# A change to a kernel

A Trainium2 kernel in Tile. Each change is traced through the code before it is run; then its result is given, and at the end why.

## The inputs

From the reference program:

~~~python
D_MODEL = 1024
BATCH = 1
SEQ = 256
DEPTH = 1
ATT_Q_HEADS = 8
ATT_KV_HEADS = 2
ATT_HEAD_DIM = 64
WINDOW = 128
ATT_BLOCK = 128
GLA_HEADS = 4
GLA_DK = 64
GLA_DV = 128
GLA_GATE_RANK = 16
GLA_GATE_NORMALIZER = 16.0
GLA_CHUNK = 64
N_EXPERTS = 32
TOP_K = 4
D_EXPERT = 1024
SWIGLU_LIMIT = 7.0
SWIGLU_ALPHA = 1.702
MOE_BLOCK = 128
NORM_EPS = 1e-6
ATT_WIDTH = ATT_Q_HEADS * ATT_HEAD_DIM
ATT_KV_WIDTH = ATT_KV_HEADS * ATT_HEAD_DIM
GLA_K_WIDTH = GLA_HEADS * GLA_DK
GLA_V_WIDTH = GLA_HEADS * GLA_DV
MIX_WIDTH = ATT_WIDTH + GLA_V_WIDTH
IN_SPLITS = (ATT_WIDTH, ATT_KV_WIDTH, ATT_KV_WIDTH, GLA_K_WIDTH, GLA_K_WIDTH, GLA_V_WIDTH, GLA_V_WIDTH, GLA_GATE_RANK)
IN_WIDTH = 2 * ATT_WIDTH + 2 * ATT_KV_WIDTH + 2 * GLA_K_WIDTH + 2 * GLA_V_WIDTH + GLA_GATE_RANK - ATT_WIDTH
HEAD_DIM = 64
NSA_HEADS = 4
NSA_W = NSA_HEADS * HEAD_DIM
NSA_CMP_LEN = 32
NSA_CMP_STRIDE = 16
NSA_CMP_HIDDEN = 256
NSA_SEL_BLOCK = 64
NSA_TOPN = 16
NSA_WINDOW = 512
MOBA_HEADS = 4
BIG = 1e9
def setup_inputs(seed=0):
    out = dict(first_inputs(seed))
    for name, value in second_inputs(seed + 1).items():
        if name != "x":
            out[name + "_2"] = value
    for name, value in third_inputs(seed + 2).items():
        if name != "x":
            out[name + "_3"] = value
    return out
def setup_inputs(seed=0):
    import zlib
    import numpy as np
    out = dict(_drawn_inputs(seed))
    spreads = {}
    factors = {'g_post_mix': 2.821,
     'g_post_ffn': 5.619,
     'sinks': 3.042,
     'b_mlp1': 4.62,
     'b_mlp2': 5.574,
     'c_3': 8.0,
     'w_ada_3': 8.0,
     'b_ada_3': 8.0,
     'norm1_3': 8.0,
     'norm2_3': 8.0,
     'w_in_3': 8.0,
     'w_ret_o_3': 8.0,
     'q_norm_3': 8.0,
     'kv_norm_3': 8.0,
     'w_uq_3': 8.0,
     'w_ukv_3': 8.0,
     'w_mla_o_3': 8.0,
     'w_out_3': 8.0,
     'w_grp_3': 8.0,
     'b_grp_3': 64.0,
     'w_exp_3': 8.0,
     'b_exp_3': 64.0,
     'w1_3': 8.0,
     'w3_3': 8.0,
     'w2_3': 8.0,
     'final_norm_3': 7.933}
    for name, (base, spread) in spreads.items():
        noise = np.random.default_rng([zlib.crc32(name.encode()), seed]).standard_normal(out[name].shape)
        drawn = base * np.exp(spread * noise) if base else spread * noise
        out[name] = __import__('jax').numpy.asarray(drawn.astype(out[name].dtype))
    for name, factor in factors.items():
        out[name] = (out[name] * factor).astype(out[name].dtype)
    return out
~~~

## The kernel

This version passes the check below. Parts that the changes do not touch are left out, as marked.

~~~python
import itertools
import math
from contextlib import ExitStack, contextmanager
import numpy as np
import concourse.bass as bass
import concourse.tile as tile
from concourse import mybir
F32 = mybir.dt.float32
F32R = mybir.dt.float32r
I32 = mybir.dt.int32
U32 = mybir.dt.uint32
AF = mybir.ActivationFunctionType
ALU = mybir.AluOpType
AX = mybir.AxisListType
PSUM = bass.MemoryType.PSUM
# ... lines 16 to 18 left out
P = 128
T = 256
D = 1024
KD = 8
# ... lines 23 to 31 left out
        self.ring.add(ctx.enter_context(tc.tile_pool(name="ring", bufs=RING)), RING)
# ... lines 33 to 49 left out
        self.before = self.cload("before", [P, P], pool)
# ... lines 51 to 92 left out
    def bank(self, use="x"):
        return self.ps[use].tile([P, 512], F32, tag="b", name="bank")
# ... lines 95 to 142 left out
    def add(self, pool, bufs, turn=False):
# ... lines 144 to 173 left out
    K, N = w.shape
# ... lines 175 to 199 left out
def consts1():
    o = {"ident": np.eye(P, dtype=np.float32)}
# ... lines 202 to 222 left out
    def __init__(self, K, c, w, b, pool=None):
        nc = K.nc
        pool = pool or K.const
        self.K, self.w = K, w
# ... lines 227 to 232 left out
    def tile(self, n, pe):
        K, nc = self.K, self.K.nc
        wv = K.wtile(K.a[self.w][n]).rearrange("p (k n) -> p k n", k=KD)
        if pe:
            ps = K.bank()[:, :256]
            for k in range(KD):
                self.dot(ps, wv, k)
            return n, True, ps
        acc = self.pool.tile([P, 256], F32, tag="acc", name="acc")
        nc.vector.tensor_scalar(acc, wv[:, 0], self.c[:, 0:1], None, op0=ALU.mult)
        for k in range(1, KD):
            nc.vector.scalar_tensor_tensor(acc, wv[:, k], self.c[:, k:k + 1], acc, op0=ALU.mult, op1=ALU.add)
        return n, False, acc
# ... lines 246 to 254 left out
    def columns(self, n, quarters, acc, kept=False):
        K, nc = self.K, self.K.nc
# ... lines 257 to 260 left out
        ps = K.bank()
# ... lines 262 to 276 left out
    def tiles(self, ns, pe=False):
# ... lines 278 to 290 left out
        self.w, self.ps, self.acc = [], [], []
# ... lines 292 to 294 left out
        K = self.ad.K
# ... lines 296 to 310 left out
    ps = K.bank()[:, :T]
# ... lines 312 to 314 left out
def fold(K, sq, nk):
    for k in range(2, nk, 2):
        K.nc.vector.tensor_add(sq[:, 0:2], sq[:, 0:2], sq[:, k:k + 2])
def rstd_rows(K, pool, sq, nk, width, eps):
    nc = K.nc
    if nk > 3:
        fold(K, sq, nk)
        nk = 2
    ps = rstd_sum(K, sq, nk)
    r = pool.tile([P, T], F32, tag="rstd", name="rstd")
    nc.scalar.activation(out=r, in_=ps, func=AF.Sqrt, scale=1.0 / width, bias=K.eps(eps))
    nc.vector.reciprocal(r, r)
    return r
def mm_fm(K, out, w, j, x, first=True, last=True):
# ... lines 329 to 343 left out
def mm_tm(K, out, w, c, x, t, k0=0, first=True, last=True):
# ... lines 345 to 353 left out
        K.nc.tensor.matmul(out, lhsT(k), rhs(k), start=k == 0, stop=k == KD - 1)
def square_rows(K, pool, x, nk=KD):
    sq = pool.tile([P, nk, T], F32, tag="sq", name="sq")
    for k in range(0, nk, 2):
        K.nc.scalar.activation(out=sq[:, k:k + 2], in_=x[:, k:k + 2], func=AF.Square)
    return sq
def to_split(K, pool, x, shape, tag, step=2):
# ... lines 361 to 368 left out
class Sums:
    def __init__(self, K, pool, keep=None, tag="lat"):
        self.K = K
# ... lines 372 to 375 left out
        self.ps = [self.K.bank("u" if "u" in self.K.ps else "x")[:, 0:1] for _ in range(2)]
# ... lines 377 to 386 left out
    def rstd(self, eps=1e-6):
        K, nc = self.K, self.K.nc
        for t in range(2):
            nc.scalar.activation(out=self.r[:, t:t + 1], in_=self.ps[t], func=AF.Sqrt, scale=1.0 / D, bias=K.eps(eps))
        nc.vector.reciprocal(self.r, self.r)
    def rows(self):
        K = self.K
        ps = K.bank()[:, :T]
        for t in range(2):
            K.nc.tensor.matmul(ps[:, 128 * t:128 * t + 128], self.r[:, t:t + 1].broadcast_to([P, P]), K.ident,
                               start=True, stop=True)
        return ps
class NormMod:
    def __init__(self, K, pool, x, scale, shift, r, split=True, keep=False):
        self.K, self.pool, self.x, self.scale, self.shift, self.r, self.split = K, pool, x, scale, shift, r, split
# ... lines 402 to 410 left out
    def add(self, k):
        nc, o, b = self.K.nc, self.o[k], self.shift[:, k:k + 1]
        if self.split:
            nc.scalar.activation(out=self.s.h[:, k], in_=o, func=AF.Identity, bias=b)
# ... lines 415 to 417 left out
        elif self.keep:
            nc.scalar.activation(out=o, in_=o, func=AF.Identity, bias=b)
def norm_mod(K, pool, x, scale, shift, eps=1e-6, split=True):
# ... lines 421 to 425 left out
def transpose_to(K, out, x, n=P):
    K.nc.tensor.transpose(out, x, K.ident[:n, :n])
def mix1(K, ad, bm, also, then, man):
# ... lines 429 to 431 left out
    K.ident = K.cload("ident", [P, P], K.perm)
    with ExitStack() as cs:
        pool = cs.enter_context(tc.tile_pool(name="m1", bufs=1))
        tmp = cs.enter_context(tc.tile_pool(name="m1t", bufs=2))
        with tc.manual_schedule(engines=MANUAL):
# ... lines 437 to 440 left out
            fold(K, sq, KD)
# ... lines 442 to 445 left out
            nc.scalar.activation(out=r, in_=ps, func=AF.Sqrt, scale=1.0 / D, bias=K.eps(1e-6))
# ... lines 447 to 486 left out
        def decays():
# ... lines 488 to 497 left out
            for c in range(2):
                nc.scalar.activation(out=z[:, c], in_=psz[:, c], func=AF.Identity, bias=gb[:, c:c + 1])
# ... lines 500 to 502 left out
            nc.scalar.activation(out=e, in_=e, func=AF.Ln, bias=1.0)
# ... lines 504 to 518 left out
        def attention():
# ... lines 520 to 540 left out
            for t in (1, 0):
# ... lines 542 to 563 left out
                for n in range(8):
                    nc.scalar.activation(out=s[:, n, :S], in_=s[:, n, :S], func=AF.Exp, bias=m[:, n:n + 1],
# ... lines 566 to 593 left out
        def linear():
# ... lines 595 to 654 left out
            on = pool.tile([P, 2, 4, P], F32, name="on")
# ... lines 656 to 676 left out
            nc.scalar.activation(out=ss, in_=ss, func=AF.Sqrt, scale=1.0 / 128, bias=K.eps(1e-6))
# ... lines 678 to 725 left out
        sums = Sums(K, pool, K.const, "sq")
# ... lines 727 to 737 left out
class Residual:
    def __init__(self, K, pool, y, eps=1e-6):
        self.K, self.y, self.eps = K, y, eps
        self.ss = pool.tile([P, 2, 2], F32, tag="yss", name="yss")
    def square(self, t, n, junk):
        self.K.nc.scalar.activation(out=junk, in_=self.y[t][n], func=AF.Square, accum_out=self.ss[:, t, n:n + 1])
# ... lines 744 to 749 left out
    def norm(self, pool):
        K, nc, ss = self.K, self.K.nc, self.ss
# ... lines 752 to 754 left out
        nc.scalar.activation(out=rs, in_=rs, func=AF.Sqrt, scale=1.0 / D, bias=K.eps(self.eps))
# ... lines 756 to 767 left out
        self.ps = []
# ... lines 769 to 776 left out
            self.K.nc.vector.scalar_tensor_tensor(x[:, k + j], self.ps[k // 2][:, j], self.s[:, k + j:k + j + 1], x[:, k + j],
                                                  op0=ALU.mult, op1=ALU.add)
E1 = 32
WIDE, NARROW, SLIM = 128, 64, 32
WIDES, NARROWS = 5, 11
CAPS = [NARROW] + [WIDE] * (WIDES - 1) + [NARROW] * NARROWS + [SLIM] * (E1 - WIDES - NARROWS)
GATHER = 2 * WIDE
def grouped():
    w, n, s = (iter([p for p in range(1, E1) if CAPS[p] == c]) for c in (WIDE, NARROW, SLIM))
    out = [(0,)]
    for kinds in [(s, s, s, s)] + [(n, s, w, s), (n, n, s)] * 3 + [(n, s, w, s), (n, s)]:
        out.append(tuple(p for k in kinds for p in [next(k, None)] if p is not None))
    rest = [*w, *n, *s]
    return out + [tuple(rest[i:i + 4]) for i in range(0, len(rest), 4)]
GROUPS = grouped()
EXTRA = 4
def host2(i):
    o = {}
    f = lambda n: np.asarray(i[n])
    o["w_router"] = np.ascontiguousarray(f("w_router")[0].reshape(KD, P, E1).transpose(1, 0, 2)).reshape(P, KD * E1)
    key = E1 - 1 - np.arange(E1) + np.where(np.arange(E1) == 0, 1 << 16, 0)
    p = np.zeros((P, 99), np.float32)
    p[:E1, 0] = f("b_router").reshape(E1)
    p[:, 1:33], p[:, 33] = key, np.tile(key, 4)
    p[:, 34:98] = np.kron(np.eye(2), np.tile(np.eye(32), (2, 1)))
    p[:, 98] = np.arange(P) % 64
    o["route1_p"] = p
    w = f("w_mlp1")[0].reshape(E1, 4, 2, P, 2, 512, 2)
    o["w_mlp1"] = np.ascontiguousarray(w.transpose(0, 4, 1, 3, 2, 6, 5)).reshape(E1 * 8, P, 2048)
    b = f("b_mlp1")[0].reshape(E1, 2, 512, 2)
    o["b_mlp1"] = np.ascontiguousarray(b.transpose(1, 0, 3, 2)).reshape(2 * E1, D)
    w = f("w_mlp2")[0].reshape(E1, 4, 2, P, D)
    o["w_mlp2"] = np.ascontiguousarray(w.transpose(0, 1, 3, 2, 4)).reshape(E1 * 4, P, 2048)
    o["b_mlp2"] = np.ascontiguousarray(f("b_mlp2")[0])
    return o
def consts2():
    o = {}
    o["iota"] = np.tile(np.arange(P, dtype=np.float32), (P, 1))
    o["iota_p"] = np.arange(P, dtype=np.float32).reshape(P, 1)
    o["iota_32"] = (np.arange(P) % 32).astype(np.float32).reshape(P, 1)
    o["before"] = np.triu(np.ones((P, P), np.float32), 1)
    o["iota64"] = (np.arange(P) % 64).astype(np.float32).reshape(P, 1)
    o["sel32"] = np.tile(np.eye(32, dtype=np.float32), (4, 1))
    return o
class Best:
    def __init__(self, K, pool, logits, n, k, room=None):
        nc = K.nc
        self.K, self.pool, self.n, self.k = K, pool, n, k
        v = self.v = pool.tile([P, 2, 8], F32, name="topv")
        ix = pool.tile([P, 2, 8], U32, name="topi")
        for t in range(2):
            nc.vector.max(out=v[:, t], in_=logits[:, t])
            nc.vector.max_index(out=ix[:, t], in_max=v[:, t], in_values=logits[:, t])
        xf = pool.tile([P, 2, k], F32, name="topf")
        nc.vector.tensor_copy(xf, ix[:, :, :k])
        self.oh = pool.tile([P, 2, k, n], F32, name="toph") if room is None else room
        for t in range(2):
            nc.vector.tensor_tensor(self.oh[:, t], K.iota[:, :n].rearrange("p (a n) -> p a n", a=1).broadcast_to([P, k, n]),
                                    xf[:, t].rearrange("p (k a) -> p k a", a=1).broadcast_to([P, k, n]), op=ALU.is_equal)
        self.mask = pool.tile([P, 2, n], F32, name="topm")
        nc.vector.reduce_sum(self.mask, self.oh.rearrange("p t k n -> p t n k"), axis=AX.X)
    def softmax(self):
        nc, k, v = self.K.nc, self.k, self.v
        d = self.pool.tile([P, 2, k], F32, name="smk")
        s = self.pool.tile([P, 2], F32, name="sms")
        nc.vector.tensor_tensor(d, v[:, :, :k], v[:, :, 0:1].broadcast_to([P, 2, k]), op=ALU.subtract)
        for t in range(2):
            nc.scalar.activation(out=d[:, t], in_=d[:, t], func=AF.Exp, accum_out=s[:, t:t + 1])
        nc.vector.reciprocal(s, s)
        for t in range(2):
            nc.vector.tensor_scalar(d[:, t], d[:, t], s[:, t:t + 1], None, op0=ALU.mult)
        return d
    def dense(self, pool, g):
        nc, n, k, oh = self.K.nc, self.n, self.k, self.oh
        for t in range(2):
            nc.vector.tensor_tensor(oh[:, t], oh[:, t], g[:, t].rearrange("p (k a) -> p k a", a=1).broadcast_to([P, k, n]),
                                    op=ALU.mult)
        gd = pool.tile([P, 2, n], F32, name="gates")
        nc.vector.reduce_sum(gd, oh.rearrange("p t k n -> p t n k"), axis=AX.X)
        return gd
# ... lines 857 to 874 stand in the diff
    l = Logits(K, pool, w, b)
    for k in range(KD):
        l.add(hT, k)
    l.columns()
    return l.rows()
def two_parts(K, pool, gd):
    gp = pool.tile([P, *gd.shape[1:], 2], F32R, name="gp")
    K.nc.scalar.copy(gp[:, :, :, 0], gd)
    K.nc.vector.tensor_tensor(gp[:, :, :, 1], gd, gp[:, :, :, 0].bitcast(F32), op=ALU.subtract)
    return gp
class Routes:
    def __init__(self, K, pool, mask, n, between=lambda: None):
        nc = K.nc
        self.K, self.n = K, n
        ps = K.bank()
        nc.tensor.matmul(ps[:, 0:n], K.before, mask[:, 0], start=True, stop=True)
        nc.tensor.matmul(ps[:, n:2 * n], K.ones, mask[:, 0], start=True, stop=False)
        nc.tensor.matmul(ps[:, n:2 * n], K.before, mask[:, 1], start=False, stop=True)
        nc.tensor.matmul(ps[0:1, 64:64 + n], K.ones[:, 0:1], mask[:, 0], start=True, stop=False)
        nc.tensor.matmul(ps[0:1, 64:64 + n], K.ones[:, 0:1], mask[:, 1], start=False, stop=True)
        between()
        self.rank = pool.tile([P, 2, n], F32, name="rank")
        nc.vector.scalar_tensor_tensor(self.rank, mask, -1000.0, ps[:, 0:2 * n].rearrange("p (t n) -> p t n", t=2),
                                       op0=ALU.mult, op1=ALU.add)
        nc.vector.tensor_scalar_add(self.rank, self.rank, 1000.0)
        self.count = pool.tile([1, n], F32, name="count")
        nc.vector.tensor_copy(self.count, ps[0:1, 64:64 + n])
    def rest(self, pool, gd, cap):
        K, nc, n = self.K, self.K.nc, self.n
        self.gd = gd
        ps = K.bank()
        for t in range(2):
            transpose_to(K, ps[:n, 128 * t:128 * t + 128], self.rank[:, t])
            transpose_to(K, ps[:n, 256 + 128 * t:384 + 128 * t], gd[:, t])
        if cap:
            self.gp = two_parts(K, pool, gd)
        self.rankT = pool.tile([n, T], F32R, name="rankT")
        self.gateT = pool.tile([n, T], F32, name="gateT")
        nc.scalar.copy(self.rankT, ps[:n, :T])
        nc.scalar.copy(self.gateT, ps[:n, T:])
    def check(self, pool, cap):
        nc = self.K.nc
        top = pool.tile([1, 1], F32, name="topc")
        nc.vector.tensor_tensor(self.count, self.count, cap, op=ALU.subtract)
        nc.vector.reduce_max(top, self.count, axis=AX.X)
        nc.vector.tensor_scalar(top, top, 0.0, None, op0=ALU.is_gt)
        self.over = pool.tile([1, 1], I32, name="over")
        nc.vector.tensor_copy(self.over, top)
def halves(K, pool):
    K.iota64 = K.cload("iota64", [P, 1], pool)
class Tokens:
    def __init__(self, K, pool, hT):
        self.K, self.hT, self.ps = K, hT, {}
        self.h = pool.tile([P, 2, D], F32R, name="tokh")
        self.l = pool.tile([P, 2, D], F32R, name="tokl")
    def rows(self, q):
        n, t = q // 2, q % 2
        ps = self.ps[q] = self.K.bank()
        for k in range(4):
            transpose_to(self.K, ps[:, 128 * k:128 * k + 128], self.hT[:, 4 * n + k, 128 * t:128 * t + 128])
    def h_of(self, q):
        t, c = q % 2, slice(512 * (q // 2), 512 * (q // 2) + 512)
        self.K.nc.scalar.copy(self.h[:, t, c], self.ps[q])
    def l_of(self, q):
        t, c = q % 2, slice(512 * (q // 2), 512 * (q // 2) + 512)
        self.K.nc.vector.tensor_tensor(self.l[:, t, c], self.ps[q], self.h[:, t, c].bitcast(F32), op=ALU.subtract)
    def split(self, q):
        self.h_of(q)
        self.l_of(q)
def tokens(K, pool, hT):
    tok = Tokens(K, pool, hT)
    for q in range(4):
        tok.rows(q)
        tok.split(q)
    return tok
class Order:
    def __init__(self, K, pool, key):
        n = E1
        self.nc, self.pool = K.nc, pool
        self.mask = pool.tile([P, 2, 4, n], F32, name="mask4")
        self.perm = pool.tile([P, n], F32R, name="perm")
        self.ids = pool.tile([1, n], I32, name="ids")
        self.both = pool.tile([P, 2, 2, n], F32, name="byplace")
# ... lines 958 to 976 left out
        more = tmp.tile([P, 1], F32, bufs=1, name="omore")
        nc.vector.tensor_scalar(cap, pos, float(WIDES), float(WIDE - NARROW), op0=ALU.is_lt, op1=ALU.mult)
        nc.vector.tensor_scalar(more, pos, 0.0, float(NARROW - WIDE), op0=ALU.is_equal, op1=ALU.mult)
        nc.vector.tensor_tensor(cap, cap, more, op=ALU.add)
        nc.vector.tensor_scalar(more, pos, float(WIDES + NARROWS), float(NARROW - SLIM), op0=ALU.is_lt, op1=ALU.mult)
        nc.vector.scalar_tensor_tensor(cap, more, float(SLIM), cap, op0=ALU.add, op1=ALU.add)
# ... lines 983 to 986 left out
        ps = K.bank()
# ... lines 988 to 999 left out
        ps = K.bank()
# ... lines 1001 to 1005 left out
        ps = K.bank()
# ... lines 1007 to 1014 left out
    def caps(self, K, tmp, R, cap):
        nc, n = K.nc, E1
        each = tmp.tile([P, n], F32, bufs=1, name="ocaps")
        nc.vector.tensor_scalar(each[:n], K.ident[:n, :n], cap[:n], None, op0=ALU.mult)
        ps = K.bank()
# ... lines 1020 to 1042 left out
        ps = K.bank()[:, :8 * n].rearrange("p (j n) -> p j n", j=8)
# ... lines 1044 to 1057 left out
    def __init__(self, K, pool, R, ctr, base, cap=None):
# ... lines 1059 to 1065 left out
        row = lambda v: v.rearrange("p (a n) -> p a n", a=1).broadcast_to([P, 2, n])
# ... lines 1067 to 1072 left out
        nc.vector.tensor_tensor(t2, R.rank, row(oh), op=ALU.mult)
        nc.vector.reduce_sum(rank[:, :, 0], t2, axis=AX.X)
        nc.vector.tensor_scalar(rank, rank, off, None, op0=ALU.subtract)
        nc.vector.tensor_tensor(t2, R.gd, row(oh), op=ALU.mult)
        nc.vector.reduce_sum(gate[:, :, 0], t2, axis=AX.X)
        sel = pool.tile([P, 1], F32R, tag="psel", name="psel")
        nc.vector.tensor_scalar(sel, K.iota_32, ctr, None, op0=ALU.is_equal)
# ... lines 1080 to 1088 left out
    at = [sum(caps[:e]) for e in range(len(caps))]
# ... lines 1090 to 1100 left out
        ps = K.bank()[:, :C]
# ... lines 1102 to 1110 left out
    ps = K.bank()
# ... lines 1112 to 1136 left out
        ps = [K.bank() for _ in range(2)]
# ... lines 1138 to 1154 left out
        K.fold32, K.iota64 = rp[:, 34:98], rp[:, 98:99]
# ... lines 1156 to 1176 left out
        K.ring.add(cs.enter_context(tc.tile_pool(name="morering", bufs=EXTRA)), EXTRA)
# ... lines 1178 to 1311 left out
        banks.enter_context(K.banks(x=8))
# ... lines 1313 to 1319 left out
        self.K, self.pool, self.x, self.gs, self.b1, self.cap = K, pool, x, gs, b1, cap
# ... lines 1321 to 1337 left out
    def up(self, half, tiles=(0, 1, 2, 3)):
        K = self.K
# ... lines 1340 to 1345 left out
        K, nc, cap = self.K, self.K.nc, self.cap
# ... lines 1347 to 1372 left out
        K = self.K
# ... lines 1374 to 1396 left out
    for o, ps, v in ((g, u[0], b[0]), (l, u[1], b[1])):
# ... lines 1398 to 1499 left out
    ps = K.bank()
    nc.tensor.matmul(ps[:8, :384], tab, bk, start=True, stop=True)
    row = tmp.tile([8, 384], F32, name="row")
# ... lines 1503 to 1516 left out
        ps = K.bank()
# ... lines 1518 to 1524 left out
class Attend:
    def __init__(self, K, pool, tmp):
        self.K, self.pool, self.tmp = K, pool, tmp
    def probs(self, q, k, bias, out, gate=None):
        K, nc, tmp = self.K, self.K.nc, self.tmp
        nh = 2 * len(q)
        sv = {}
        for t in (1, 0):
# ... lines 1533 to 1541 left out
            for c in range(len(q)):
                for u in range(2):
                    n = 2 * c + u
                    nc.vector.tensor_tensor_reduce(s[:, n], ps[u][:, c, :S], bias(n, S), scale=1.0, scalar=NEG,
                                                   op0=ALU.add, op1=ALU.max, accum_out=m[:, n:n + 1])
            nc.vector.tensor_scalar_mul(m, m, -1.0)
            for n in range(nh):
                nc.scalar.activation(out=s[:, n], in_=s[:, n], func=AF.Exp, bias=m[:, n:n + 1], accum_out=z[:, n:n + 1])
# ... lines 1550 to 1571 left out
def mixers2(K, x, res, bias, mixed, pool, tmp, output):
# ... lines 1573 to 1592 left out
        ps = K.bank().rearrange("p (c t) -> p c t", c=2)
# ... lines 1594 to 1598 left out
        ps = K.bank().rearrange("p (t n) -> p t n", t=2)
# ... lines 1600 to 1602 left out
    def kept(ps, name, scale=1.0):
# ... lines 1604 to 1623 left out
    at = Attend(K, pool, tmp)
    wbias = lambda h0: (lambda n, S: bias[:, h0 + n, 256 - S:])
# ... lines 1626 to 1634 left out
    def hgrn():
# ... lines 1636 to 1711 left out
        nc.scalar.activation(out=hs, in_=hs, func=AF.Sqrt, scale=1.0 / 64, bias=K.eps(1e-6))
# ... lines 1713 to 1717 left out
        ps = K.bank().rearrange("p (c t) -> p c t", c=2)
# ... lines 1719 to 1727 left out
    def compress():
# ... lines 1729 to 1750 left out
        for v in range(2):
# ... lines 1752 to 1762 left out
            for c in range(2):
                for i in range(2):
                    nc.tensor.matmul(ps[:, 16 * c:16 * c + 15], h[:, 128 * c:128 * c + 128], K.ident[:30, 15 * i:15 * i + 15],
                                     start=i == 0, stop=i == 1)
            for c in range(2):
                nc.scalar.activation(out=hid[v][:, c], in_=ps[:, 16 * c:16 * c + 15], func=AF.Gelu_apprx_tanh,
                                     bias=cb1[:, 2 * v + c:2 * v + c + 1])
            yield
        ps = K.bank()
# ... lines 1772 to 1774 left out
        ps = K.bank()
# ... lines 1776 to 1778 left out
    def nsa():
# ... lines 1780 to 1789 left out
        for t, S in ((0, 7), (1, 15)):
# ... lines 1791 to 1799 left out
            for u in range(2):
                nc.vector.tensor_tensor(s[:, u::2], ps[u][:, :32].rearrange("p (c s) -> p c s", c=2)[:, :, :S],
                                        bias[:, u:4:2, 159 - 128 * t::16][:, :, :S], op=ALU.add)
# ... lines 1803 to 1813 left out
        for t, S in ((0, 7), (1, 15)):
# ... lines 1815 to 1839 left out
    def conv():
# ... lines 1841 to 1857 left out
        ps = K.bank().rearrange("p (c t) -> p c t", c=2)
# ... lines 1859 to 1867 left out
        nc.scalar.activation(out=va, in_=va, func=AF.Sqrt, bias=K.eps(1e-5))
        nc.vector.reciprocal(va, va)
        for c in range(2):
            nc.vector.tensor_sub(cv[:, c], cv[:, c], mu)
            nc.vector.scalar_tensor_tensor(cv[:, c], cv[:, c], cp[:, 2 + c:3 + c], va, op0=ALU.mult, op1=ALU.mult)
            nc.scalar.activation(out=cv[:, c], in_=cv[:, c], func=AF.Silu, bias=cp[:, 4 + c:5 + c])
        yield
        ps = K.bank().rearrange("p (c t) -> p c t", c=2)
# ... lines 1876 to 1886 left out
def mix2(K, x, res, bias, ad, man):
    nc, tc, a = K.nc, K.tc, K.a
    ada = ad.steps((1, 0, 4, 3))
    with ExitStack() as cs:
# ... lines 1891 to 1904 left out
        with tc.tile_pool(name="n1", bufs=1) as pool, tc.tile_pool(name="n1t", bufs=2) as tmp:
            mixers2(K, x, res, bias, mixed, pool, tmp, output)
# ... lines 1907 to 1983 left out
        sums = Sums(K, p2, K.const)
# ... lines 1985 to 2002 left out
class LayerNorm:
    def __init__(self, K, pool, x, xn, yb, g, b):
        self.K, self.x, self.xn, self.yb, self.g, self.b = K, x, xn, yb, g, b
# ... lines 2006 to 2008 left out
    def stats(self, t):
        K, nc, xn, mv = self.K, self.K.nc, self.xn, self.mv
# ... lines 2011 to 2016 left out
        nc.scalar.activation(out=r, in_=mv[:, t, 1:2], func=AF.Sqrt, bias=K.eps(1e-5))
# ... lines 2018 to 2024 left out
    def affine(self, k):
        nc, x, g, b, ps = self.K.nc, self.x, self.g, self.b, self.ps[k // 2]
        nc.vector.tensor_scalar(x[:, k], ps[:, 0], g[:, k:k + 1], b[:, k:k + 1], op0=ALU.mult, op1=ALU.add)
        k += 1
        nc.scalar.activation(out=x[:, k], in_=ps[:, 1], func=AF.Identity, scale=g[:, k:k + 1], bias=b[:, k:k + 1])
# ... lines 2030 to 2090 left out
def mix3(K, x, sums, ad, late, g, early, wide, man):
# ... lines 2092 to 2096 left out
    with ExitStack() as cs:
# ... lines 2098 to 2129 left out
        ps = proj(1)
# ... lines 2131 to 2184 left out
        def attention():
            for c in range(0, KD, 4):
                sv = {}
                for t in (1, 0):
# ... lines 2189 to 2204 left out
                    for n in range(4):
                        nc.scalar.activation(out=s[:, n], in_=s[:, n], func=AF.Exp, bias=m[:, n:n + 1],
# ... lines 2207 to 2256 left out
        def head(hd):
# ... lines 2258 to 2285 left out
            nc.scalar.activation(out=rs, in_=mvv[:, :, 1], func=AF.Sqrt, bias=K.eps(1e-6))
# ... lines 2287 to 2334 left out
        sums = Sums(K, cs.enter_context(tc.tile_pool(name="p3s", bufs=1, side="right")))
# ... lines 2336 to 2367 left out
        K.fold32 = rp[:, 33:97]
# ... lines 2369 to 2481 left out
        with K.banks(x=8):
# ... lines 2483 to 2492 left out
        self.K, self.pool = K, pool
# ... lines 2494 to 2508 left out
        nc, pool, K = self.K.nc, self.pool, self.K
# ... lines 2510 to 2548 left out
        ps = K.bank()[:, :ne * cap].rearrange("p (e s) -> p e s", e=ne)
# ... lines 2550 to 2555 left out
    ps = K.bank()
# ... lines 2557 to 2576 left out
        self.K, self.w13, self.w2 = K, w13, w2
# ... lines 2578 to 2589 left out
        K, nc = self.K, self.K.nc
# ... lines 2591 to 2605 left out
        K, w = self.K, 2 * self.cap
        self.ps = K.bank()[:, :2 * w].rearrange("p (c n s) -> p c n s", c=2, n=2)
# ... lines 2608 to 2614 left out
        nc, ps = self.K.nc, self.ps
# ... lines 2616 to 2638 left out
        ps = K.bank().rearrange("p (k t) -> p k t", k=2)
# ... lines 2640 to 2685 left out
def program(tc, a):
    with ExitStack() as ctx:
        K = Kern(ctx, tc, a)
        nc = K.nc
        with K.scope("c3"):
# ... lines 2691 to 2703 left out
            with tc.tile_pool(name="bias", bufs=1) as pool:
                bias = pool.tile([P, 8, T], F32, name="bias")
                nc.gpsimd.dma_start(out=bias, in_=kept)
                sums, late = mix2(K, x, res, bias, ad3, man)
# ... lines 2708 to 2731 left out
~~~

## The check

Each version is built for the chip and then run in the instruction-level simulator with its race detector on. The run must end, and the outputs must be finite and agree with the reference within bounds. A version can fail by a data race, a semaphore race, a deadlock, NaN or inf, wrong values, a read of memory that it has not written, or a refusal by the build. The simulator fills memory that was never written with NaN and refuses most reads of bytes that still belong to an earlier tile. Tile gives a tile its slot at its first write; tiles of one tag take their slots in the order in which the code first writes them, while other ready work may be reordered; a deadlock over slots is found when the kernel is built.

## Change 1, to the kernel above

~~~diff
--- before.py
+++ after.py
@@ -857,18 +857,23 @@
 class Logits:
     def __init__(self, K, pool, w, b):
         self.K, self.pool, self.w, self.b, self.n = K, pool, w, b, w.shape[-1]
-        self.ps = K.bank()[:self.n, :T]
+        self.ps = K.bank()[:, :T]
     def add(self, hT, k):
-        self.K.nc.tensor.matmul(self.ps, self.w[:, k], hT[:, k], start=k == 0, stop=k == KD - 1)
+        r = 64 * (k % 2)
+        self.K.nc.tensor.matmul(self.ps[r:r + self.n], self.w[:, k], hT[:, k], start=k < 2, stop=k >= KD - 2)
     def columns(self):
-        self.lT = self.pool.tile([self.n, T], F32, name="lT")
-        self.K.nc.scalar.activation(out=self.lT, in_=self.ps, func=AF.Identity, bias=self.b)
+        nc, n = self.K.nc, self.n
+        self.lT = self.pool.tile([P, T], F32, name="lT")
+        nc.vector.tensor_copy(self.lT[64:64 + n], self.ps[64:64 + n])
+        nc.scalar.activation(out=self.lT[:n], in_=self.ps[:n], func=AF.Identity, bias=self.b)
     def rows(self):
         K, nc, n = self.K, self.K.nc, self.n
         lg = self.pool.tile([P, 2, n], F32, name="lg")
         ps = K.bank()[:, :2 * n].rearrange("p (t n) -> p t n", t=2)
         for t in range(2):
-            transpose_to(K, ps[:, t], self.lT[:, 128 * t:128 * t + 128], n)
+            for r in (64, 0):
+                s = slice(r, r + n)
+                nc.tensor.matmul(ps[:, t], self.lT[s, 128 * t:128 * t + 128], K.ident[s, s], start=r == 64, stop=r == 0)
         nc.vector.tensor_copy(lg, ps)
         return lg
 def logits(K, pool, hT, w, b):
~~~

### Trace

1. The diff, hunk by hunk.
- `__init__`: `self.ps` grows from `K.bank()[:self.n, :T]` to `[:, :T]`. It is the same bank (tag "b", [128, 512] fp32), now all 128 partitions and 256 columns.
- `add`: chunk k writes `self.ps[r:r + n]` with r = 64·(k % 2). `start=k < 2`, `stop=k >= KD - 2`. This gives two accumulation groups in one bank.
- `columns`: `lT` grows from [n, 256] to [128, 256]. A new VectorE copy moves `ps[64:64+n]` to `lT[64:64+n]`. The ScalarE Identity with bias is cut to `[:n]`.
- `rows`: each transpose becomes two plain matmuls, r = 64 then r = 0, accumulating into `ps[:, t]`, with `K.ident[s, s]` as the moving operand.

2. Value of n. `self.n = w.shape[-1]`. For the first router, `w_router` is laid out [P, KD·E1] with E1 = 32, so n = 32. Other callers of `Logits` are in lines left out, so their n and the dtype of `w` and `hT` cannot be read. The trace runs with n = 32.

3. `add`, by hand, KD = 8.
- k=0: r=0, partitions 0–31, start.
- k=1: r=64, partitions 64–95, start.
- k=2: r=0, accumulate. k=3: r=64, accumulate.
- k=6: r=0, stop. k=7: r=64, stop.

Does the start at k=1 clear the written-bits of the even group? The Trainium skill, PSUM — Partial Sum Buffer, states that a first matmul clears the whole bank only on the 32-partition quadrants it writes, and that groups in different quadrants are independent. k=0 touches quadrant 0 and k=1 touches quadrant 2. Both groups keep their bits, so `ps[0:32]` is the sum over even k and `ps[64:96]` the sum over odd k.

4. Are the two groups allowed to write one bank side by side? Both take `self.w[:, k]` and `hT[:, k]` from partition 0 over 128 rows, so they share one row tile. They differ only in the column tile, 0 against 64, set by the output's start partition. The same page allows different column tiles into one bank on disjoint partitions. Start partition 64 is one of the legal positions 0/32/64/96. With n = 32 this closes.

5. `columns`: who wrote what is read? `ps[64:96]` was written by k = 1, 3, 5, 7 and `ps[:32]` by k = 0, 2, 4, 6. The copy reads fp32 PSUM on VectorE and writes SBUF on the same partitions, which is legal. The two readers are on different engines and in different quadrants of the bank (2 and 0), and they write disjoint partitions of `lT`. The bias `self.b` stays on partitions 0–31 with input and output. It is added once, to the even half only, so the total carries it once.

6. `lT` size. It is 256 × 4 = 1024 bytes per partition before and after, since only the partition count changed. Partitions 32–63 and 96–127 are never written. `rows` reads only `s = 64:96` and `s = 0:32`, and both are written in step 5, so no NaN fill is reached.

7. `rows`, operands, t = 0.
- r=64: stationary `lT[64:96, 0:128]` (K = 32, M = 128), moving `K.ident[64:96, 64:96]` (K = 32, N = 32), output `ps[:, 0]`, which is 128 partitions × columns 0–31, start.
- r=0: stationary `lT[0:32, 0:128]`, moving `K.ident[0:32, 0:32]`, same output, stop.

`ident` is `np.eye(P)`, so each diagonal block is a 32×32 identity. Stationary and moving operands start on the same partition in each matmul. The sum would be the odd half transposed plus the even half transposed, which is the right logit. `ident` already serves as an fp32 moving operand in `Sums.rows`, and `lT` is F32, so the dtypes match.

8. Written-bits in `rows`. The t=0, r=64 start clears all four quadrants of the bank and sets columns 0–31, and r=0 adds there. The t=1, r=64 start clears the bits again, not the data, and writes columns 32–63, and r=0 adds there. Group t=0 is finished before the second clear in program order, so its data stands. In program order the arithmetic is right.

9. Neighbours on TensorE in `rows`. The four matmuls have row positions 64, 0, 64, 0, each with K = 32. The Trainium skill, TensorE: Matmul & The Clock Gate, states that the row tile follows the operands' start partition. It also states that small-K matmuls in distinct row groups run concurrently, a few nanoseconds apart. Matmuls start and end in program order, but their spans overlap. All four write the one bank taken by `ps = K.bank()[:, :2 * n]`, on all 128 partitions, so they share every quadrant. The first pair even writes the same columns.

10. Does anything hold the r=0 matmul until the r=64 matmul has finished? The PSUM page states that different row tiles must not access one bank at once and that software has to synchronise them. It measured a collision error from 4 fp32 columns per matmul upward, and these write 32. Tile gives two TensorE instructions queue order only, which does not cover writes from different row tiles into one bank. The printed lines hold no wait, manual dependency or second PSUM tile between the two matmuls.

11. Could the data dependencies separate them? The r=64 matmul waits on the VectorE copy and the r=0 matmul on the ScalarE activation. Neither wait is tied to the other matmul's completion. By t=1 both producers are already waited for, so (t=0, r=0), (t=1, r=64) and (t=1, r=0) issue back to back with alternating row tiles. The old code used row tile 0 for both transposes, so this conflict is new. It is an unordered pair of writes to one PSUM bank, independent of schedule.

12. Remaining places. `nc.vector.tensor_copy(lg, ps)` reads columns 0–63, all written, after the last matmul. The bank count is unchanged, with one in `__init__` and one in `rows`, so no new slot cycle arises. Rounding shifts only by summation order.

13. Weighing. The split accumulation, the bias, the reads of `lT` and the values all close. The one fault shown by the printed lines is the row-tile 64 and row-tile 0 matmuls writing the same bank and quadrants with only queue order between them. The forecast is a data race, a PSUM bank conflict, reported at the first such pair in `rows`. A pass would need the check to accept queue order across row tiles.

Verdict before the run: it fails with a data race (chance of passing: 22 in 100).

### Result

The version failed with a data race.

~~~text
PsumBankConflict: PSUM bank conflict (core 0): PE WRITE(bank_1764) and the earlier PE WRITE(bank_1764) both use PSUM bank 5, partitions 0-31, and nothing orders them: the earlier instruction is PE instruction #908 and engine PE is only synchronized with PE instructions through #902. PSUM collision: two Tensor Engine matmuls from different row tiles (stationary operands at SBUF partitions 64 and 0, tiling mode 32x128) write the same PSUM bank quadrant (partitions 0-127 and 0-127) without ordering. The PE array runs different row tiles of one tiling mode concurrently; on trn2 this is NRT error 1004 (PSUM_COLLISION) at 4 or more fp32 columns per matmul and silently wrong sums at 1-2 columns.
Prior Instruction I-1765 :  PE Matmult wait:S[DVE_49]>=194 out=[dt.float32@bank_1764_set:[[512, 128], [1, 32]]] in=[dt.float32@ident_109_set+8256:[[128, 32], [1, 32]], dt.float32@lT_1750_set+16384:[[256, 32], [1, 128]]] start_tensor_calc=True stop_tensor_calc=False tile_size=(32, 128) tile_position=(64, 0) 
Current Instruction I-1766 :  PE Matmult wait:S[Activation_49]>=150 out=[dt.float32@bank_1764_set:[[512, 128], [1, 32]]] in=[dt.float32@ident_109_set:[[128, 32], [1, 32]], dt.float32@lT_1750_set:[[256, 32], [1, 128]]] start_tensor_calc=False stop_tensor_calc=True tile_size=(32, 128) tile_position=(0, 0) 
~~~

## Trying a fix

Steps 9 to 11 found it: I-1765 at tile_position (64, 0), then I-1766 at (0, 0), both write bank_1764. A repair must give both matmuls one row tile; contracting all 128 partitions does so without another bank, provided `lT`'s unwritten partitions are zeroed.

~~~diff
--- before.py
+++ after.py
@@ -865,4 +865,5 @@
         nc, n = self.K.nc, self.n
         self.lT = self.pool.tile([P, T], F32, name="lT")
+        nc.vector.memset(self.lT, 0.0)
         nc.vector.tensor_copy(self.lT[64:64 + n], self.ps[64:64 + n])
         nc.scalar.activation(out=self.lT[:n], in_=self.ps[:n], func=AF.Identity, bias=self.b)
@@ -874,5 +875,5 @@
             for r in (64, 0):
                 s = slice(r, r + n)
-                nc.tensor.matmul(ps[:, t], self.lT[s, 128 * t:128 * t + 128], K.ident[s, s], start=r == 64, stop=r == 0)
+                nc.tensor.matmul(ps[:, t], self.lT[:, 128 * t:128 * t + 128], K.ident[:, s], start=r == 64, stop=r == 0)
         nc.vector.tensor_copy(lg, ps)
         return lg
~~~

All four matmuls in `rows` now use the full-height row tile, so queue order suffices. Column block `K.ident[:, s]` selects one half; zeros remove the other half and the cleared partitions. Bank count and `lT` size stay the same. The remaining risks are other callers whose n or dtype is not printed and the changed summation order, which could move a close routing choice; both seem smaller than the cured fault. Chance of passing: 83 in 100.

The patched version passed the check.

The run passes: the full-height matmuls, two for each t, remove the row-tile conflict, and the memset keeps their wider reads of `lT` off unwritten memory; neither hunk was tested alone, and the patched version was not run on a chip. The patch gives up the separate row tiles in `rows`, and the r = 64 matmul now depends on the ScalarE write too, since it reads all of `lT`; the split in `add` stays. "A repair must give both matmuls one row tile" is too strong: a PSUM bank per row tile with the two halves added afterwards, or a wait for completion at each change of row tile, would also serve. No other printed line needs mending.

## Why change 1 failed

The deciding rule is in the Trainium skill, PSUM — Partial Sum Buffer: different row tiles may not access one bank at once, and software must order them. Before the change, both transposes read `lT` from partition 0, in one row tile, so queue order was enough.

A chip would be harmed too (not run): that page reports error 1004 from 4 fp32 columns, and these matmuls write 32.

The trace in hindsight. Steps 9 and 10 decided it. The message confirms step 11's split of waits, VectorE for r = 64 and ScalarE for r = 0. It also confirms step 13's first pair, start then stop at output offset 0, which is t = 0. It settles step 13's doubt: the check does not accept queue order across row tiles of one tiling mode. Step 2 took n = 32 with the callers left out, and `[1, 32]` in both instructions confirms it for this call. `add` and the two PSUM reads in `columns` stand unchanged in the patched version, in line with steps 3 to 5. Step 6 holds for the narrow reads of the change; the patched version reads all of `lT` and so needs its memset.

To carry over. When a change writes matmuls of K below 128 into one PSUM bank and quadrant, to the same columns or to others, compare the start partitions of their operands. Different starts mean different row tiles, and between matmuls of one tiling mode TensorE queue order alone does not keep their writes there apart.
